# A change to a kernel

A Trainium2 kernel in raw Bass. Each change is traced through the code before it is run; then its result is given, and at the end why.

## The inputs

From the reference program:

~~~python
D_MODEL = 1024
BATCH = 1
SEQ = 256
DEPTH = 2
GRID_W = 64
CTX_LEN = 256
EPS = 1e-6
MLA_HEADS = 8
Q_LORA = 256
KV_LORA = 128
QK_NOPE = 64
QK_ROPE = 32
V_HEAD = 64
QK_HEAD = QK_NOPE + QK_ROPE
ROPE_BASE = 10000.0
Q_BLOCK = 128
FNET_GROUPS = 4
FNET_GROUP_DIM = 64
FNET_C = FNET_GROUPS * FNET_GROUP_DIM
CONV_C = 256
CONV_W = 31
N_BRANCH = 3
PEER_HEADS = 8
N_KEYS = 128
N_EXPERTS = N_KEYS * N_KEYS
D_KEY = 128
PEER_TOPK = 16
PEER_CHUNK = 128
KV_IN = KV_LORA + QK_ROPE
REST_SPLITS = [Q_LORA, Q_LORA + FNET_C, Q_LORA + FNET_C + 2 * CONV_C]
IN_COLS = KV_IN + Q_LORA + FNET_C + 2 * CONV_C + N_BRANCH * D_MODEL
HEAD_DIM = 64
N_HEADS = D_MODEL // HEAD_DIM
SWA_Q_HEADS = N_HEADS // 2
SWA_KV_HEADS = max(1, SWA_Q_HEADS // 4)
MOBA_HEADS = N_HEADS - SWA_Q_HEADS
SWA_WIDTH = SWA_Q_HEADS * HEAD_DIM
SWA_KV_WIDTH = SWA_KV_HEADS * HEAD_DIM
MOBA_WIDTH = MOBA_HEADS * HEAD_DIM
MIX_WIDTH = SWA_WIDTH + MOBA_WIDTH
SWA_WINDOW = 128
SWA_BLOCK = 128
MOBA_BLOCK = 256
def setup_inputs(seed=0):
    out = dict(first_inputs(seed))
    for name, value in second_inputs(seed + 1).items():
        if name != "x":
            out[name + "_2"] = value
    return out
def setup_inputs(seed=0):
    import zlib
    import numpy as np
    out = dict(_drawn_inputs(seed))
    spreads = {}
    factors = {'ctx': 3.669,
     'g_norm1': 6.839,
     'g_ckv': 8.0,
     'g_cq': 8.0,
     'g_qn': 8.0,
     'g_kn': 8.0,
     'b_dw': 6.181,
     'g_cln': 8.0,
     'b_cln': 8.0,
     'g_norm2': 4.405,
     'ada_b_2': 8.919,
     'mix_b_in_2': 20.298,
     'attn_sinks_2': 18.407,
     'group_gain_2': 22.096,
     'norm_pre_2': 6.517,
     'norm_post_2': 7.055}
    for name, (base, spread) in spreads.items():
        noise = np.random.default_rng([zlib.crc32(name.encode()), seed]).standard_normal(out[name].shape)
        drawn = base * np.exp(spread * noise) if base else spread * noise
        out[name] = __import__('jax').numpy.asarray(drawn.astype(out[name].dtype))
    for name, factor in factors.items():
        out[name] = (out[name] * factor).astype(out[name].dtype)
    return out
~~~

## The kernel

This version passes the check below. Parts that the changes do not touch are left out, as marked.

~~~python
import math
from collections import deque
from contextlib import contextmanager
import concourse.bass as bass
import numpy as np
from concourse import mybir
F32 = mybir.dt.float32
U32 = mybir.dt.uint32
ALU = mybir.AluOpType
ACT = mybir.ActivationFunctionType
AX = mybir.AxisListType.X
P = 128
D = 1024
KD = D // P
S = 256
EPS = 1e-6
LOW = -3.0e38
H1, NOPE, ROPE, VH = 8, 64, 32, 64
QK = NOPE + ROPE
QL, KVL = 256, 128
KV_IN = KVL + ROPE
FC, CC, TAPS = 256, 256, 31
PAD = TAPS // 2
IN1 = KV_IN + QL + FC + 2 * CC + 3 * D
ZG0 = KV_IN + QL + FC + 2 * CC
NKEY, TOPK = 128, 16
# ... lines 27 to 33 stand in the diff
TB = 8
DFF = 2816
FCH = 256
HA, HKV, HB, HD = 8, 2, 8, 64
NFM = 13
VW = HKV * HD + HB * HD
NEG = -1e30
EARLY = 24
LATE_W = 384
A_G1, A_G2, A_BMOD, A_GCKV, A_GCQ, A_WDW, A_BDW, A_GCLN, A_BCLN, A_N = (
    0, 8, 16, 64, 65, 67, 67 + 2 * TAPS, 69 + 2 * TAPS, 71 + 2 * TAPS, 73 + 2 * TAPS)
B_BADA, B_PRE, B_POST, B_BIN, B_GG, B_N = 0, 72, 96, 120, 120 + NFM, 128 + NFM
class Signal:
    def __init__(self, sem):
        self.sem, self.n = sem, 0
def done(eng, ins, sig):
    sig.n = sig.n + 1
    ins.then_inc(sig.sem, 1)
    eng.wait_ge(sig.sem, sig.n)
def pairs(eng, n, body):
    for s in range(min(n, 2)):
        body(0, s, True)
    if n // 2 > 1:
        with eng.Fori(1, n // 2) as i:
            body(i, 0, False)
            body(i, 1, False)
    if n % 2 and n > 1:
        body(n // 2, 0, False)
def root(act, powered, after, n, x):
    act.wait_ge(after.sem, n)
    act.activation(x, x, ACT.Sqrt).then_inc(powered.sem, 1)
class Program:
    def __init__(self, nc, a, out, scratch):
        self.nc, self.a, self.out, (self.scratch, self.kept, self.later_gates) = nc, a, out, scratch
        self.held = []
        self.n_phase = 0
        self.n_buffers = 0
    def sb(self, name, shape, dt=F32):
        self.n_buffers += 1
        c = self.nc.sbuf_tensor(f"{name}_{self.n_buffers}", shape, dt)
        t = c.__enter__()
        self.held.append(c)
        return t
    def release(self, to):
        while len(self.held) > to:
            self.held.pop().__exit__(None, None, None)
    @contextmanager
    def phase(self, *names, ahead=None):
        nc = self.nc
        self.n_phase += 1
        sems = [nc.alloc_semaphore(f"p{self.n_phase}_{n}") for n in (*names, "ahead")]
        signals = [Signal(s) for s in sems]
        landed = signals.pop()
        self.ahead = (ahead, landed) if ahead else None
        with nc.Block() as block:
            yield block, *signals
            if self.ahead:
                @block.sync
                def _(sp):
                    self.fetch(sp)
        nc.clear_and_free_semaphores(sems)
        nc.all_engine_barrier()
    def fetch(self, sp):
        if self.ahead:
            (start, landed), self.ahead = self.ahead, None
            sp.wait_ge(landed.sem, 16 * start(sp, landed))
    def request(self, sp):
        (start, landed), self.ahead = self.ahead, None
        return landed, 16 * start(sp, landed)
    def first_unit(self, weights, width=512):
        def start(sp, landed):
            slot = self.wring[:, 0, 0:KD * width].rearrange("p (k n) -> p k n", k=KD)
            sp.dma_start(slot, weights(0)).then_inc(landed.sem, 16)
            return 1
        return start
    def memory(self):
        nc, sb = self.nc, self.sb
        self.psc = nc.psum_tensor("ps", [P, 8, 512], F32)
        self.ps = self.psc.__enter__()
        self.held.append(self.psc)
# ... lines 114 to 130 left out
        nc, a, ps, mod, xT, ident = self.nc, self.a, self.ps, self.mod, self.xT, self.ident
# ... lines 132 to 204 left out
        nc, ps, xT, mod, mT = self.nc, self.ps, self.xT, self.mod, self.qT
# ... lines 206 to 288 left out
        nc, ps, a, xT, hT = self.nc, self.ps, self.a, self.xT, self.hT
# ... lines 290 to 857 left out
        nc, ps, hT, branch = self.nc, self.ps, self.hT, self.branch
# ... lines 859 to 953 left out
        nc, ps, hT, branch, xT, mod = self.nc, self.ps, self.hT, self.branch, self.xT, self.mod
# ... lines 955 to 1182 left out
        nc, ps, a, hT = self.nc, self.ps, self.a, self.hT
# ... lines 1184 to 1336 left out
        nc, ps, a, ident, wring = self.nc, self.ps, self.a, self.ident, self.wring
# ... lines 1338 to 1671 left out
    def memory_gather(self):
# ... lines 1673 to 1680 left out
        self.diag = sb("diag", [P, 3, GRP - min(BYDVE), P])
# ... lines 1682 to 1689 left out
    def experts(self, l, weights):
        tiles = 2
        nc, ps, a, ident = self.nc, self.ps, self.a, self.ident
# ... lines 1693 to 1697 left out
        def by_dve(G):
            return BYDVE[G // NG]
# ... lines 1700 to 1727 left out
        def mixed_banks(t):
            return 2 * (t % 2)
# ... lines 1730 to 1734 left out
        with self.phase("turned", "hready", "dotted", "gelud", "weighed", "summed", "diagd", "mixed", "joined", "turned2",
# ... lines 1736 to 1738 left out
                block, turned, hready, dotted, gelud, weighed, summed, diagd, mixed, joined, turned2,
# ... lines 1740 to 1744 left out
            def _(pe):
# ... lines 1746 to 1751 left out
                def turn_acc(t):
                    pe.wait_ge(joined.sem, 2 * (t + 1))
# ... lines 1754 to 1772 left out
                def mix(G, before):
                    t, n, d = G // NG, G % NG, by_dve(G)
                    for i in range(GRP - d):
                        pe.wait_ge(diagd.sem, before + (i + 1))
                        for b in range(2):
                            m = nc.tensor.matmul(ps[:, mixed_banks(t) + b, :], diag[:, G % 3, i, :], v_of(G, d + i)[:, b * 512:(b + 1) * 512],
# ... lines 1779 to 1835 left out
            def _(act):
# ... lines 1837 to 1864 left out
                def join_first():
                    act.wait_ge(mixed.sem, pe_before(NG))
                    for b in range(2):
                        nc.scalar.activation(acc[:, 0, b * 512:(b + 1) * 512], ps[:, mixed_banks(0) + b, :], ACT.Copy).then_inc(joined.sem, 1)
                self.norm_act(act, 0, rooted, scaled, normed)
                for h in range(H1):
                    act.wait_ge(full.sem, h + 1)
                    if h >= 2:
                        act.wait_ge(sfull.sem, h - 1)
                    nc.scalar.activation(qp[:, h % 2, :], ps[:, h % 4, 0:S], ACT.Copy).then_inc(copied.sem, 1)
                    if h == 0:
                        out(0)
                    elif h > 1:
                        out(h - 1)
                    if h == 3:
                        copy_h(0)
                out(H1 - 1)
                exp_part(0)
                exp_part(1)
                copy_h(1)
                for G in range(ALL):
                    if quiet(G):
                        q0, q1 = quiet(G)
                        each = GRP - by_dve(G)
                        with act.Fori(0, (q1 - q0) // 3) as i:
                            for x in range(3):
                                bend(q0 + x, i * (3 * GRP) + GRP * (q0 + x))
                                spread_out(q0 + x, i * 3 + (q0 + x), i * (3 * each) + pe_before(q0 + x - 3))
                    elif not inside(G):
                        bend(G, GRP * G)
                        for i, when in TAIL_AT.items():
                            if when == G:
                                exp_part(i)
                        spread_out(G, G, pe_before(G - 3) if G >= 3 else None)
                    if G == NG:
                        join_first()
                    for h in row_at.get(G, ()):
                        copy_row(h)
            @block.sync
            def _(sp):
                sp.dma_start(slot(1), weights(1)).then_inc(w1.sem, 16)
                for G in range(ALL):
                    if G in row_at:
                        if row_at[G][0] == 0:
                            sp.wait_ge(listed.sem, len(PARTS))
                            sp.dma_start(bias_of_bucket, a["rel_bias"]).then_inc(tabled.sem, 16)
                            sp.dma_start(distances, a["distance_rows"]).then_inc(tabled.sem, 16)
                            sp.dma_start(self.wring[32:34, 0, 4096:4096 + 16 * P], a["mask_of_head"]).then_inc(tabled.sem, 16)
                        for h in row_at[G]:
                            sp.wait_ge(rowed.sem, h + 1)
                            sp.dma_start(self.scratch[h, 0:P * 512].rearrange("(p j) -> p j", j=512),
                                         bias_row[:, h % 4, :]).then_inc(stored[h % 4].sem, 16)
                for k in range(4):
                    sp.wait_ge(stored[k].sem, 64)
            @block.vector
            def _(dve):
                v = nc.vector
                def dot(G):
                    t, n = G // NG, G % NG
                    if n == 0:
                        dve.wait_ge(hready.sem, 2 * (t + 1))
                    for j in range(GRP):
                        dve.wait_ge(landed[at_of(G, j)].sem, 16 * (G // 3 + 1))
                        v.tensor_tensor_reduce(out=junk[:], in0=u_of(G, j), in1=htok[:, t % 2, :], scale=1.0, scalar=0.0,
                                               op0=ALU.mult, op1=ALU.add, accum_out=dots[:, G % 3, j:j + 1]).then_inc(dotted.sem, 1)
                        dve.wait_ge(dotted.sem, GRP * G + j + 1)
                def weigh(G):
                    t, n, s = G // NG, G % NG, G % 3
                    dve.wait_ge(gelud.sem, G + 1)
                    v.tensor_tensor(wgt[:, s, :], wgt[:, s, :], gate[:, t, n * GRP:(n + 1) * GRP], ALU.mult).then_inc(weighed.sem, 1)
                    dve.wait_ge(weighed.sem, G + 1)
                def add_up(G):
                    t, n = G // NG, G % NG
                    o = acc[:, t % 2, :]
                    for j in range(by_dve(G)):
                        w = wgt[:, G % 3, j:j + 1]
                        if n == 0 and j == 0:
                            ins = v.tensor_scalar(o, v_of(G, j), w, None, ALU.mult)
                        else:
                            ins = v.scalar_tensor_tensor(o, v_of(G, j), w, o, ALU.mult, ALU.add)
                        ins.then_inc(summed.sem, 1)
                        dve.wait_ge(summed.sem, dve_before(G) + j + 1)
                def join(t):
# ... lines 1948 to 1954 stand in the diff
                        x = xT[:, k, t * P:(t + 1) * P]
                        done(dve, v.scalar_tensor_tensor(x, ps[:, 6 + k // 4, (k % 4) * P:(k % 4 + 1) * P],
                                                         mod[:, 5 * KD + k, t // 2:t // 2 + 1], x, ALU.mult, ALU.add), added)
                def head_lists(h):
                    dve.wait_ge(first.sem, h + 1)
                    for g in (2 * h, 2 * h + 1):
                        self.route_list(dve, routed, g)
                    self.route_sums(dve, routed, slice(h, h + 1))
                    self.route_head(dve, routed, h)
                def pick_part(i):
                    t, heads = PARTS[i]
                    self.route_shift(dve, shifted, t, heads)
                    for part in range(3):
                        self.route_pick(dve, routed, part, heads)
                    self.route_ids(dve, routed, 0, t, heads, listed)
                def gate_part(i):
                    t, heads = PARTS[i]
                    self.route_gate(dve, routed, exped, t, i + 1, heads)
                def route_ahead(G):
                    if G in HEAD_AT:
                        head_lists(HEAD_AT[G])
                    elif LIST_FROM <= G < LIST_FROM + 8:
                        if G == LIST_FROM:
                            dve.wait_ge(rest.sem, H1)
                        for g in (2 * (G - LIST_FROM), 2 * (G - LIST_FROM) + 1):
                            self.route_list(dve, routed, g, later[:, g // 2, g % 2 * NKEY:(g % 2 + 1) * NKEY])
                    elif HEADS_FROM <= G < HEADS_FROM + 4:
                        if G == HEADS_FROM:
                            self.route_sums(dve, routed, slice(0, H1))
                        for h in (2 * (G - HEADS_FROM), 2 * (G - HEADS_FROM) + 1):
                            self.route_head(dve, routed, h)
                    for i, when in TAIL_AT.items():
                        if when == G:
                            pick_part(i)
                            gate_part(i)
                self.norm_dve(dve, 0, affd, rooted, scaled)
                for h in range(2):
                    head_lists(h)
                    pick_part(h)
                for G in range(ALL):
                    if row_at.get(G, (1,))[0] == 0:
                        dve.wait_ge(tabled.sem, 48)
                        done(dve, v.tensor_copy(spread_bias[0:32], bias_of_bucket.unsqueeze(2).to_broadcast([32, 16, P])), spread)
                    dot(G)
                    if G == NG + 1:
                        residual(0)
                    if G == 0:
                        gate_part(0)
                        gate_part(1)
                    route_ahead(G)
                    weigh(G)
                    add_up(G)
                join(tiles - 1)
                residual(tiles - 1)
    def first_layer(self, l, both):
        nc, a = self.nc, self.a
        T = 2 * S if both else S
        hT = self.hT
        mods = self.modulation_weights(a["w_mod"][0])
        if l == 0:
            self.opening(a["cols_first"][0], mods, 4, A_BMOD)
        base = len(self.held)
        self.memory_route()
        mixer = len(self.held)
        self.memory_mixer()
        load = self.merge_unit(l)[1]
        self.mixer(l, T, mods if l == 0 else None)
        def w_of(name):
            return lambda j: a[name][l, :, bass.ds(j * 512, 512)].rearrange("(k p) n -> p k n", p=P)
        ada = self.modulation_weights(a["ada_w"][l], 1)
        later = (ada, 1 + l, EARLY // KD, 2)
        if both:
            self.merge(l, S, S, self.first_unit(w_of("w_out")), later)
            self.residual_out(w_of("w_out"), S, self.first_unit(w_of("w_query")))
            self.memory_scores_first()
            self.scores_first(l, 2, w_of("w_query"), False, ahead=lambda sp, landed: load(sp, 0, 0, landed))
            self.merge_routing(l, w_of("w_out"), self.first_unit(w_of("w_query")))
            self.scores_first(l, 0, w_of("w_query"), True, mods=self.modulation_weights(a["w_mod"][1]))
            self.release(mixer)
            self.memory_hybrid()
# ... lines 2035 to 2062 left out
        nc, ps, a, ones, ident, cond = self.nc, self.ps, self.a, self.ones, self.ident, self.cond
# ... lines 2064 to 2907 left out
~~~

## The check

Each version is built for the chip and then run in the instruction-level simulator with its race detector on. The run must end, and the outputs must be finite and agree with the reference within bounds. A version can fail by a data race, a semaphore race, a deadlock, NaN or inf, wrong values, a read of memory that it has not written, or a refusal by the build. The simulator fills memory that was never written with NaN and refuses most reads of bytes that still belong to an earlier tile. The race detector takes semaphore waits and drains, with what follows from them, as order. Queue order serves between TensorE's matmuls and transposes, except in the row-tile case below; on another engine it does not order a compute instruction's write after an earlier compute instruction's read, whatever the distance. It also counts as data races, when nothing orders them, two engines on one PSUM bank and 32-partition quadrant, reads included; two matmuls from different row tiles of one tiling mode into one bank and quadrant; and two Pool instructions in which different Q7 cores both read or both write the same 16 partitions, the cores being counted from each operand's start partition. A wait on an engine's compute instruction covers its earlier compute instructions. Most reads of SBUF or PSUM bytes last written under another tensor's name are refused, padding included.

## Change 1, to the kernel above

~~~diff
--- before.py
+++ after.py
@@ -27,7 +27,7 @@
 NEXP = NKEY * NKEY
 COLS = H1 * TOPK
 GRP = 4
-BYDVE = (0, 2)
+BYDVE = (0, 0)
 PAIRS, OWN = 12, 8
 FIRST_OWN, FIRST_PAIRS, LAG = 4, 8, 2
 FIRSTS = 16
@@ -1948,7 +1948,7 @@
                     dve.wait_ge(mixed.sem, pe_before(NG * (t + 1)))
                     for b in range(2):
                         o = acc[:, t % 2, b * 512:(b + 1) * 512]
-                        v.tensor_tensor(o, o, ps[:, mixed_banks(t) + b, :], ALU.add).then_inc(joined.sem, 1)
+                        v.tensor_copy(o, ps[:, mixed_banks(t) + b, :]).then_inc(joined.sem, 1)
                 def residual(t):
                     dve.wait_ge(turned2.sem, t + 1)
                     for k in range(KD):
~~~

### Trace

1. The diff in order:
   - Hunk 1: `BYDVE = (0, 2)` becomes `(0, 0)`. It touches the per-tile split of each four-row group between `add_up` on VectorE and `mix` on TensorE, so also `diag`, `diagd`, `mixed`, `summed` and the counts `pe_before`/`dve_before`.
   - Hunk 2: in `join(t)`, `tensor_tensor(o, o, ps[...], ALU.add)` becomes `tensor_copy(o, ps[...])`. It touches `acc[:, t % 2]`, banks `mixed_banks(t)+b` and `joined`.

2. Sizes. `diag` has `GRP - min(BYDVE)` = 4 entries per slot before and after, so no buffer grows. COLS = 8*16 = 128 and GRP = 4; `join_first` at `G == NG` and `NG * (t + 1)` fit NG = 32 groups per tile and ALL = 64. The definitions are left out.

3. Does `mix` stay in range in tile 1? For G=32, d=0 gives i=0..3, touching `diag[:, 2, 0..3, :]` and `v_of(32, 0..3)`. In the middle, G=45 uses slot 0, and G=63 uses slot 0, again with i up to 3. Entry 3 exists, and tile 0 already used all four. Tile 1 accumulates in banks 2 and 3, as it did. The flag arguments of the matmul are left out. The shape of the call depends on G, i and d, and tile 0 is the d=0 case.

4. Do the counts agree? `mix` waits for `before + (i+1)` on `diagd`. One `mixed` count per i is the reading under which `pe_before(NG)` serves `join_first`: 128 after tile 0. Tile 1 formerly added 64 and now adds 128, giving 256 at `pe_before(64)`. The wait in `join(1)` uses the same function. The body of `pe_before` is left out, but its callers treat it as the sum of `GRP - by_dve`.

5. Do the runtime loops keep step? On ScalarE, `each = GRP - by_dve(G)` becomes 4 in tile 1, so each trip advances by 12, with base `pe_before(q0 + x - 3)`. Three groups of four make 12 counts per trip. With equal splits in both tiles, the base is linear even across G=31/32, where it formerly changed slope. At G=32 the reuse of slot 2 concerns group 29, which also has four entries. The printed side agrees with itself; the Pool and PE loops are left out.

6. Does anything hang on `summed`, which now gets no increment? The only printed wait on it is inside `add_up`'s loop, `range(by_dve(G))`, which runs zero times. Every wait and increment there vanishes together. Left-out Pool waits that guard rows read by VectorE would not be issued, as in tile 0. No printed line demands a positive value.

7. Were the removed waits guarding `wgt`? `add_up` read `wgt[:, G%3, j]` on VectorE and waited for `summed`. Those reads are gone. `weigh(G)` still waits for `weighed >= G+1`, so its write is finished before the following `dot`. ScalarE's `bend(G+3)` is handed the dot count GRP*(G+3), and its body is left out. For `dots`, `weigh(G)` waits for `gelud` at G+1 before `dot(G+3)` rewrites the slot.

8. Who writes `acc[:, 1, :]` now? The old first write was the `tensor_scalar` at n=0, j=0. That is gone, so an add would have read an uninitialised or stale value. The new copy reads no `acc`; b=0 and b=1 cover columns 0..511 and 512..1023, all 1024. PE's `turn_acc(1)` waits for `joined >= 4`. Hence nothing unwritten is read.

9. Is tile 0 affected? `join` is called only with `tiles - 1` = 1; tile 0 uses `join_first`. Losing the `+ o` term therefore drops nothing, since tile 1 has no VectorE partial left.

10. Could the two engines' increments of `joined` swap? ScalarE adds 2 at G=32, and later issues the diagonals for G=33..63. `mixed` reaching 256 requires those diagonals, and completion of ScalarE's later instructions covers the earlier ones. VectorE's two increments come after that, so the value 2 is reached only by `join_first`.

11. Legality and PSUM. The copy reads fp32 in PSUM and writes SBUF on VectorE, which the Trainium skill (PSUM page) permits. By that page's collision rule, PE must be out of banks 2 and 3: `mixed >= 256` comes after the last matmul there. `residual(1)` reads banks 6 and 7 after `turned2 >= 2`.

12. Values. Tile 1 now sums 128 weighted rows in PSUM, the same path that tile 0 takes. The result differs only by rounding order.

13. Forecast. The riskiest new access is `join(1)` reading banks 2 and 3 into an `acc` slot with no earlier writer. It is closed by `dve.wait_ge(mixed.sem, pe_before(NG * (t + 1)))` and the full-width copy. The remainder is the unseen Pool and PE loops, which tile 0's zero split already exercises in form. A pass is expected.

Verdict before the run: it passes the check (chance of passing: 91 in 100).

### Result

The version passed the check.

## Why change 1 passed

A near version read memory that it had not written, or went out of bounds:

~~~text
RuntimeError: Attempt to read data for sbuf tensor acc_82 (id: 87) accessed memory that's potentially conflicting with
  - proj_77 (line 74, 
~~~

From that version to this one:

~~~diff
--- before.py
+++ after.py
@@ -1949,5 +1949,5 @@
                     for b in range(2):
                         o = acc[:, t % 2, b * 512:(b + 1) * 512]
-                        v.tensor_tensor(o, o, ps[:, mixed_banks(t) + b, :], ALU.add).then_inc(joined.sem, 1)
+                        v.tensor_copy(o, ps[:, mixed_banks(t) + b, :]).then_inc(joined.sem, 1)
                 def residual(t):
                     dve.wait_ge(turned2.sem, t + 1)
~~~

The weak point was `acc[:, 1, :]`. With `BYDVE = (0, 0)`, `add_up` runs `range(by_dve(G))` zero times in tile 1, so `v.tensor_scalar(o, v_of(G, j), w, None, ALU.mult)` at `n == 0 and j == 0`, the first writer of that slot, never issues. The near version kept `v.tensor_tensor(o, o, ps[...], ALU.add)` in `join`, so VectorE read `acc[:, 1, :]` as an input with nothing written to that slot under the name of `acc`. Its message names `acc_82` and bytes that conflict with `proj_77`, an earlier buffer; the message gives no line for the read, but the two versions differ only in `join`, and taking `acc` out of its inputs removed the error, so the read is the one there. The deciding rule comes from the stated check: most reads of bytes last written under another tensor's name are refused, as this one was.

The copy in `join` takes only PSUM as input and writes columns 0 to 511 and 512 to 1023 of the slot before `joined` reaches 4, the value that `turn_acc(1)` awaits. Nothing is lost from the sum: `mix` now runs `range(GRP - d)` with d = 0, four rows per group, so the banks `mixed_banks(1)` = 2 and 3 hold all of tile 1, and `dve.wait_ge(mixed.sem, pe_before(NG * (t + 1)))` precedes the read. Tile 0 was already built this way, with `join_first` copying its banks.

On a chip. No chip run of this version is shown, and a pass in the simulator leaves that open.

The trace in hindsight. The forecast was right. Step 8 decided it: it found the vanished first write of `acc[:, 1, :]`, foresaw the fault of keeping the add, and closed it with the copy over all 1024 columns. The near version's message bears this out. Steps 2, 3, 4, 5, 6, 7 and 10 lean on left-out lines: the definitions of `NG`, `ALL` and `pe_before`, the matmul flags, the Pool and PE loops, and the bodies of `bend` and `spread_out`. The pass settles for the simulator that those counts agree with an equal split and that no unseen wait on `summed` needs a positive value in tile 1.

To carry over. When a split constant sends all of an accumulator's work to another engine, find which instruction made the first write of that accumulator, and check that the final join overwrites it and no longer reads it.
